# Reordering the last expert pair of the MoE pipeline across the tensor, scalar and vector engines, with the matching weight-use order

A Trainium2 kernel in raw Bass, reviewed for correctness before it was run.

## The reference

~~~python
import math
import jax, jax.numpy as jnp
from jax import lax
import numpy as np
D_MODEL = 1024
BATCH = 1
SEQ = 512
DEPTH = 1
CHUNK = 64
Q_BLOCK = 128
EPS = 1e-6
H_A = 4
DH_A = 64
W_A = H_A * 2 * DH_A
H_B = 8
DH_B = 64
W_B = H_B * DH_B
H_I = 4
D_I = 64
TOPK_MAX = 256
N_MEM = 256
H_X = 4
DH_X = D_MODEL // H_X
N_GROUPS = 4
EXP_PER_GROUP = 8
N_EXPERTS = N_GROUPS * EXP_PER_GROUP
TOP_K_INNER = 2
D_EXPERT = 512
MOE_BLOCK = 256
IN_WIDTHS = (H_A * 2 * DH_A, H_A * 2 * DH_A, H_A * 2 * DH_A, H_B * DH_B, DH_B, DH_B, H_I * D_I, D_I, H_I)
D_IN = sum(IN_WIDTHS)
IN_SPLITS = tuple(sum(IN_WIDTHS[:i + 1]) for i in range(len(IN_WIDTHS) - 1))
kernel_name = "hybrid_diff_dsa_hiermoe_block"
def rms_norm(x, g):
    xf = x.astype(jnp.float32)
    y = xf * lax.rsqrt(jnp.mean(xf * xf, axis=-1, keepdims=True) + EPS)
    return (y * g.astype(jnp.float32)).astype(x.dtype)
def alibi_slopes(n):
    return jnp.asarray([2.0 ** (-8.0 * (i + 1) / n) for i in range(n)], dtype=jnp.float32)
def to_blocks(a):
    b, s = a.shape[:2]
    a = a.reshape((b, s // Q_BLOCK, Q_BLOCK) + a.shape[2:])
    return jnp.moveaxis(a, 1, 0)
def from_blocks(o):
    o = jnp.moveaxis(o, 0, 1)
    return o.reshape((o.shape[0], o.shape[1] * o.shape[2]) + o.shape[3:])
def chunk_allowed(t, s):
    return (t[:, None] // CHUNK) >= (s[None, :] // CHUNK)
def diff_attention(q, k, v, lam, slopes):
    s_len = q.shape[1]
    pos = jnp.arange(s_len, dtype=jnp.int32)
    scale = DH_A ** -0.5
    def one_block(args):
        q_blk, t = args
        sc = jnp.einsum('bqhmd,bshmd->bhmqs', q_blk, k).astype(jnp.float32) * scale
        dist = jnp.abs(t[:, None] - pos[None, :]).astype(jnp.float32)
        sc = sc - slopes[None, :, None, None, None] * dist
        sc = jnp.where(chunk_allowed(t, pos), sc, -jnp.inf)
        p = jax.nn.softmax(sc, axis=-1)
        a = p[:, :, 0] - lam * p[:, :, 1]
        return jnp.einsum('bhqs,bshe->bqhe', a.astype(v.dtype), v)
    o = lax.map(one_block, (to_blocks(q), pos.reshape(-1, Q_BLOCK)))
    return from_blocks(o)
def dsa_attention(q, k, v, q_idx, k_idx, w_idx, slopes, k_sel):
    s_len = q.shape[1]
    pos = jnp.arange(s_len, dtype=jnp.int32)
    scale = DH_B ** -0.5
    gather = jax.vmap(lambda arr, ii: arr[ii])
    def one_block(args):
        q_blk, qi_blk, wi_blk, t = args
        dots = jnp.einsum('bqhd,bsd->bqhs', qi_blk, k_idx).astype(jnp.float32)
        isc = jnp.einsum('bqhs,bqh->bqs', jax.nn.relu(dots), wi_blk.astype(jnp.float32))
        isc = jnp.where(chunk_allowed(t, pos)[None], isc, -jnp.inf)
        top_val, top_idx = lax.top_k(isc, k_sel)
        valid = top_val > -jnp.inf
        k_g = gather(k, top_idx)
        v_g = gather(v, top_idx)
        sc = jnp.einsum('bqhd,bqkd->bhqk', q_blk, k_g).astype(jnp.float32) * scale
        dist = jnp.abs(t[None, :, None] - top_idx).astype(jnp.float32)
        sc = sc - slopes[None, :, None, None] * dist[:, None]
        sc = jnp.where(valid[:, None], sc, -jnp.inf)
        p = jax.nn.softmax(sc, axis=-1)
        return jnp.einsum('bhqk,bqkd->bqhd', p.astype(v.dtype), v_g)
    o = lax.map(one_block, (to_blocks(q), to_blocks(q_idx), to_blocks(w_idx), pos.reshape(-1, Q_BLOCK)))
    return from_blocks(o)
def memory_cross_attention(xn, memn, w_cq, w_ckv, w_co):
    b, s, d = xn.shape
    m = memn.shape[1]
    q = (xn @ w_cq).reshape(b, s, H_X, DH_X)
    k, v = jnp.split((memn @ w_ckv).reshape(m and b, m, 2, H_X, DH_X), 2, axis=2)
    k, v = k[:, :, 0], v[:, :, 0]
    sc = jnp.einsum('bshd,bmhd->bhsm', q, k).astype(jnp.float32) * (DH_X ** -0.5)
    p = jax.nn.softmax(sc, axis=-1)
    o = jnp.einsum('bhsm,bmhd->bshd', p.astype(v.dtype), v).reshape(b, s, d)
    return o @ w_co
def hier_moe(x2, w_group, b_group, w_router, b_router, w1, w3, w2):
    n, d = x2.shape
    g_logits = (x2 @ w_group).astype(jnp.float32) + b_group.astype(jnp.float32)
    p_group = jax.nn.softmax(g_logits, axis=-1)
    g_idx = jnp.argmax(g_logits, axis=-1).astype(jnp.int32)
    p_g = jnp.take_along_axis(p_group, g_idx[:, None], axis=1)[:, 0]
    e_logits = ((x2 @ w_router).astype(jnp.float32) + b_router.astype(jnp.float32)).reshape(n, N_GROUPS, EXP_PER_GROUP)
    e_in = jnp.take_along_axis(e_logits, g_idx[:, None, None], axis=1)[:, 0]
    top_p, top_i = lax.top_k(jax.nn.softmax(e_in, axis=-1), TOP_K_INNER)
    gate = p_g[:, None] * top_p / jnp.sum(top_p, axis=-1, keepdims=True)
    expert = g_idx[:, None] * EXP_PER_GROUP + top_i.astype(jnp.int32)
    flat_e = expert.reshape(-1)
    n_assign = flat_e.shape[0]
    flat_tok = jnp.repeat(jnp.arange(n, dtype=jnp.int32), TOP_K_INNER)
    flat_gate = gate.reshape(-1)
    order = jnp.argsort(flat_e)
    sorted_e = flat_e[order]
    counts = jnp.bincount(flat_e, length=N_EXPERTS).astype(jnp.int32)
    padded = (counts + MOE_BLOCK - 1) // MOE_BLOCK * MOE_BLOCK
    pad_end = jnp.cumsum(padded)
    pad_start = pad_end - padded
    start = jnp.cumsum(counts) - counts
    rank = jnp.arange(n_assign, dtype=jnp.int32) - start[sorted_e]
    dest = pad_start[sorted_e] + rank
    n_blocks = -(-n_assign // MOE_BLOCK) + N_EXPERTS
    n_slots = n_blocks * MOE_BLOCK
    slot_tok = jnp.full((n_slots,), n, dtype=jnp.int32).at[dest].set(flat_tok[order])
    slot_gate = jnp.zeros((n_slots,), jnp.float32).at[dest].set(flat_gate[order])
    block_expert = jnp.minimum(
        jnp.searchsorted(pad_end, jnp.arange(n_blocks, dtype=jnp.int32) * MOE_BLOCK, side='right'),
        N_EXPERTS - 1).astype(jnp.int32)
    x_pad = jnp.concatenate([x2, jnp.zeros((1, d), x2.dtype)], axis=0)
    def expert_block(args):
        tok, gte, e = args
        xb = x_pad[tok]
        hb = jax.nn.silu(xb @ w1[e]) * (xb @ w3[e])
        return (hb @ w2[e]) * gte[:, None].astype(x2.dtype)
    y_slots = lax.map(expert_block, (slot_tok.reshape(n_blocks, MOE_BLOCK),
                                     slot_gate.reshape(n_blocks, MOE_BLOCK), block_expert))
    y = jnp.zeros((n + 1, d), x2.dtype).at[slot_tok].add(y_slots.reshape(n_slots, d))
    return y[:n]
def setup_inputs(seed: int = 0) -> dict:
    key = jax.random.key(seed)
    ks = jax.random.split(key, 32)
    def nrm(k, shape, scale):
        return jax.random.normal(k, shape, jnp.float32) * scale
    def gain(k, shape):
        return 1.0 + 0.02 * jax.random.normal(k, shape, jnp.float32)
    L, D = DEPTH, D_MODEL
    return {
        "x": nrm(ks[0], (BATCH, SEQ, D), 1.0),
        "mem": nrm(ks[1], (BATCH, N_MEM, D), 1.0),
        "mix_norm": gain(ks[2], (L, D)),
        "w_in": nrm(ks[3], (L, D, D_IN), D ** -0.5),
        "lam_q1": nrm(ks[4], (L, DH_A), 0.1),
        "lam_k1": nrm(ks[5], (L, DH_A), 0.1),
        "lam_q2": nrm(ks[6], (L, DH_A), 0.1),
        "lam_k2": nrm(ks[7], (L, DH_A), 0.1),
        "diff_subln": gain(ks[8], (L, 2 * DH_A)),
        "w_branch_a": nrm(ks[9], (L, W_A, D), W_A ** -0.5),
        "w_branch_b": nrm(ks[10], (L, W_B, D), W_B ** -0.5),
        "w_gate": nrm(ks[11], (L, D, 2 * D), D ** -0.5),
        "b_gate": nrm(ks[12], (L, 2 * D), 0.02),
        "w_out": nrm(ks[13], (L, D, D), D ** -0.5),
        "cross_norm": gain(ks[14], (L, D)),
        "mem_norm": gain(ks[15], (L, D)),
        "w_cq": nrm(ks[16], (L, D, D), D ** -0.5),
        "w_ckv": nrm(ks[17], (L, D, 2 * D), D ** -0.5),
        "w_co": nrm(ks[18], (L, D, D), D ** -0.5),
        "ffn_norm": gain(ks[19], (L, D)),
        "w_group": nrm(ks[20], (L, D, N_GROUPS), D ** -0.5),
        "b_group": nrm(ks[21], (L, N_GROUPS), 0.01),
        "w_router": nrm(ks[22], (L, D, N_EXPERTS), D ** -0.5),
        "b_router": nrm(ks[23], (L, N_EXPERTS), 0.01),
        "w1": nrm(ks[24], (L, N_EXPERTS, D, D_EXPERT), D ** -0.5),
        "w3": nrm(ks[25], (L, N_EXPERTS, D, D_EXPERT), D ** -0.5),
        "w2": nrm(ks[26], (L, N_EXPERTS, D_EXPERT, D), D_EXPERT ** -0.5),
        "final_norm": gain(ks[27], (D,)),
    }
def reference(x, mem, mix_norm, w_in, lam_q1, lam_k1, lam_q2, lam_k2, diff_subln, w_branch_a, w_branch_b,
              w_gate, b_gate, w_out, cross_norm, mem_norm, w_cq, w_ckv, w_co, ffn_norm, w_group, b_group,
              w_router, b_router, w1, w3, w2, final_norm):
    b, s, d = x.shape
    k_sel = min(TOPK_MAX, s // 4)
    slopes_a = alibi_slopes(H_A)
    slopes_b = alibi_slopes(H_B)
    h = x
    for l in range(DEPTH):
        lambda_init = 0.8 - 0.6 * math.exp(-0.3 * l)
        xn = rms_norm(h, mix_norm[l])
        q_a, k_a, v_a, q_b, k_b, v_b, q_i, k_i, w_i = jnp.split(xn @ w_in[l], IN_SPLITS, axis=-1)
        lam = (jnp.exp(jnp.sum(lam_q1[l].astype(jnp.float32) * lam_k1[l].astype(jnp.float32)))
               - jnp.exp(jnp.sum(lam_q2[l].astype(jnp.float32) * lam_k2[l].astype(jnp.float32)))
               + lambda_init)
        y_a = diff_attention(q_a.reshape(b, s, H_A, 2, DH_A), k_a.reshape(b, s, H_A, 2, DH_A),
                             v_a.reshape(b, s, H_A, 2 * DH_A), lam, slopes_a)
        y_a = (rms_norm(y_a, diff_subln[l]) * (1.0 - lambda_init)).reshape(b, s, W_A)
        y_b = dsa_attention(q_b.reshape(b, s, H_B, DH_B), k_b, v_b,
                            q_i.reshape(b, s, H_I, D_I), k_i,
                            w_i * (H_I ** -0.5 * D_I ** -0.5), slopes_b, k_sel).reshape(b, s, W_B)
        gates = jax.nn.sigmoid((xn @ w_gate[l]).astype(jnp.float32) + b_gate[l].astype(jnp.float32)).astype(h.dtype)
        g_a, g_b = jnp.split(gates, 2, axis=-1)
        merged = g_a * (y_a @ w_branch_a[l]) + g_b * (y_b @ w_branch_b[l])
        h = h + merged @ w_out[l]
        h = h + memory_cross_attention(rms_norm(h, cross_norm[l]), rms_norm(mem, mem_norm[l]),
                                       w_cq[l], w_ckv[l], w_co[l])
        y_f = hier_moe(rms_norm(h, ffn_norm[l]).reshape(b * s, d), w_group[l], b_group[l],
                       w_router[l], b_router[l], w1[l], w3[l], w2[l])
        h = h + y_f.reshape(b, s, d)
    return rms_norm(h, final_norm)
_drawn_inputs = setup_inputs
def setup_inputs(seed=0):
    import zlib
    import numpy as np
    out = dict(_drawn_inputs(seed))
    spreads = {}
    factors = {'lam_q2': 2.759,
     'b_gate': 4.429,
     'cross_norm': 6.169,
     'mem_norm': 8.0,
     'b_group': 56.736,
     'b_router': 33.808,
     'final_norm': 9.706,
     'ffn_norm': 8.0}
    for name, (base, spread) in spreads.items():
        noise = np.random.default_rng([zlib.crc32(name.encode()), seed]).standard_normal(out[name].shape)
        drawn = base * np.exp(spread * noise) if base else spread * noise
        out[name] = __import__('jax').numpy.asarray(drawn.astype(out[name].dtype))
    for name, factor in factors.items():
        out[name] = (out[name] * factor).astype(out[name].dtype)
    return out
~~~

## The kernel before

This version passed the check below.

Parts that the change does not touch are left out, as marked.

~~~python
import math
import concourse.bass as bass
from concourse import mybir
EPS = 1e-6
D = 1024
SEQ = 512
P = 128
KT = D // P
TT = SEQ // P
CHUNK = 64
H_A, DH_A = 4, 64
H_B, DH_B = 8, 64
H_I, D_I = 4, 64
K_SEL = min(256, SEQ // 4)
N_MEM = 256
MT = N_MEM // P
H_X = 4
DH_X = D // H_X
NG, EPG = 4, 8
NE = NG * EPG
DE = 512
BLK = 64
TOPK = 2
MAX_OVER = SEQ * TOPK // (BLK + 1) + 1
N_BLOCKS = -(-(NE + MAX_OVER + 1) // 2) * 2
NQ = N_BLOCKS // 2
NOQ = NQ - NE // 2
NONE_AT = 2048
LAMBDA_INIT = 0.8 - 0.6 * math.exp(-0.3 * 0)
BIG = 1e30
TAKEN = -3e38
NROUND = K_SEL // 8
C_QA, C_KA, C_VA = 0, 512, 1024
C_QB, C_KB, C_VB = 1536, 2048, 2112
C_QI, C_KI, C_WI = 2176, 2432, 2496
def build(nc, x, mem, mix_norm, w_in, lam_q1, lam_k1, lam_q2, lam_k2, diff_subln, w_branch_a, w_branch_b,
# ... lines 37 to 39 left out
    ACT, ALU, AX = mybir.ActivationFunctionType, mybir.AluOpType, mybir.AxisListType
# ... lines 41 to 47 left out
    KB = 1024
    R_RAW = region(48 * KB)
    R_W = region(32 * KB)
    R_A = region(32 * KB)
    R_B = region(32 * KB)
    R_C = region(41 * KB)
    R_H = region(16 * KB)
    R_S = region(8 * KB - 1200)
    WORK1, DIST, ZERO = R_S, R_S + KB, R_S + 3 * KB
    small_at = [4 * KB]
    WCH = 2048
# ... lines 59 to 61 left out
    CO_PART = 1
    E_SLOTS = [R_A, R_RAW + 32 * KB, R_B, R_RAW, R_RAW + 16 * KB, R_W + 16 * KB * CO_PART, R_W + 16 * KB * (1 - CO_PART), R_B + 16 * KB, R_A + 16 * KB]
    NS = len(E_SLOTS)
# ... lines 65 to 99 left out
    RT = 1988
    rt = at("rt", [P, RT], f32, R_C, 8 * KB)
    NW = 64
# ... lines 103 to 112 left out
    XT = [at(f"XT{b}", [P, KT, P], f32, R_C, (24, 8)[b] * KB) for b in (0, 1)]
    sg = at("sg", [P, DE], f32, R_C, 20 * KB)
    Hs = at("Hs", [P, DE], f32, R_C, 22 * KB)
    HT = at("HT", [P, 4, P], f32, R_C, 28 * KB)
# ... lines 117 to 119 left out
    S = at("S", [P, SEQ], f32r, R_C, 39 * KB)
# ... lines 121 to 221 left out
    xrows = nc.dram_tensor("xrows", (SEQ, D), f32).ap()
    ps = [nc.alloc_psum_tensor(f"ps{b}", [P, 512], f32) for b in range(8)]
# ... lines 224 to 240 left out
    CH_K = 0
    chunks.append((68, [(win[:, :, C_VB:C_VB + 64], 0, KT, 0, 64), (win[:, :, C_WI:C_WI + 4], 0, KT, 64, 4)]))
    CH_VBWI = 1
    CH_QI = fm_chunk(win, C_QI)
    CH_QA = [fm_chunk(win, C_QA + 256 * j) for j in (0, 1)]
    CH_KA = [fm_chunk(win, C_KA + 256 * j) for j in (0, 1)]
    CH_VA = tm_chunks(win, C_VA)
    CH_QB = [fm_chunk(win, C_QB + 256 * j) for j in (0, 1)]
    CH_G = [fm_chunk(wg, 256 * j) for j in range(8)]
    CH_BR = []
# ... lines 251 to 254 left out
    CH_WO = [tm_chunks(wo, 512 * n) for n in (0, 1)]
    CH_CK = [fm_chunk(wckv, 256 * j) for j in range(4)]
    CH_CV = [tm_chunks(wckv, D + 512 * n) for n in (0, 1)]
    CH_CQ = [fm_chunk(wcq, 256 * j) for j in range(4)]
    CH_CO = [tm_chunks(wco, 512 * n) for n in (0, 1)]
    NCH = len(chunks)
    assert CH_CO[1] % 2 == CO_PART
    RING = 3
# ... lines 263 to 270 left out
    A_UNITS = [("A", qt, hd) for qt in range(TT) for hd in range(H_A)]
    B_UNITS = [("B", qt, pair) for qt in range(TT) for pair in range(H_B // 2)]
    UNITS = A_UNITS + B_UNITS
# ... lines 274 to 433 left out
    blk_loaded, xt_done, xt_kept, e_wused = sem("blk_loaded"), sem("xt_done"), sem("xt_kept"), sem("e_wused")
    sg_done, gg_done, h_done, turned, ht_kept = sem("sg_done"), sem("gg_done"), sem("h_done"), sem("turned"), sem("ht_kept")
    y_half, yh_kept, yl_kept, s_done = sem("y_half"), sem("yh_kept"), sem("yl_kept"), sem("s_done")
    comb_made, comb_added = sem("comb_made"), sem("comb_added")
    over_loaded, over_pe, over_act, over_dve = (sem(f"over_{n}") for n in ("loaded", "pe", "act", "dve"))
    xf_pooled = sem('xf_pooled')
    xf_stored, x_tab, x_found = sem("xf_stored"), sem("x_tab"), sem("x_found")
    diag_made, rows_made, gate_tab, gates_found = sem("diag_made"), sem("rows_made"), sem("gate_tab"), sem("gates_found")
    rows_spread = sem("rows_spread")
    cleared = sem("cleared")
    over_seen, over_clear, over_tab, over_chain = sem("over_seen"), sem("over_clear"), sem("over_tab"), sem("over_chain")
    over_found, over_x, over_link = sem("over_found"), sem("over_x"), sem("over_link")
    over_read = sem("over_read")
    u_half, out_by_root, out_rooted, out_done = (sem(n) for n in ("u_half", "out_by_root", "out_rooted", "out_done"))
    out_scaled = [sem(f"out_scaled{t}") for t in range(TT)]
    NORMS, SUM_UPTO, OUT_UPTO, NORM_NO = {}, {}, {}, {}
    roots = [0]
    for name, tiles in (("x", TT), ("ya", 1), ("mem", MT), ("h1", TT), ("h2", TT), ("out", TT)):
        NORM_NO[name] = roots[0] + 1
        roots[0] += {"x": TT // 2, "h2": TT, "out": TT // 2}.get(name, 1)
        NORMS[name] = tiles
        OUT_UPTO[name] = sum(NORMS.values())
        SUM_UPTO[name] = sum(n for a, n in NORMS.items() if a != "ya")
    T_NO = {}
    for s in steps:
        if s[0] in ("xT", "yT", "mT", "cT") or s[0] == "av" and UNITS[s[1]][0] == "B":
            T_NO[s] = len(T_NO) + 1
    def kv(qt):
        return P * (qt + 1)
    halves = [s[1] for s in steps if s[0] == "tm" and s[3] == 0]
    def used_when(n):
        if n in halves:
            return half_used, halves.index(n) + 1
        if n - 1 in halves:
            key = ("tm", n - 1, (MT if n - 1 in CH_CV else TT) - 1)
        elif n == CH_VBWI:
            key = ("vbwi",)
        elif n == CH_K:
            key = ("fm", n, 0)
        elif n in CH_BR:
            key = ("merge", n, 1, 0)
        else:
            key = ("fm", n, 1)
        return bank_full[use[key][0]], use[key][1] + 1
    MERGES = [s for s in steps if s[0] == "merge"]
    LAST_CAV = ("cav", H_X - 1, 1)
    NPAIR = NE // 2
    SEQ_W = []
    for p in range(NPAIR + 1):
        for q, c in ((p, 0), (p, 1), (p - 1, 4), (p - 1, 5), (p, 2), (p, 3)):
            if 0 <= q < NPAIR:
                SEQ_W += [(2 * q, c), (2 * q + 1, c)]
    W_AT = {ec: n for n, ec in enumerate(SEQ_W)}
    def both_used(p, c):
        return W_AT[2 * p + 1, c] + 1
    HALVED = [(0, 0), (0, 1), (0, 2), (1, 0), (1, 1)] + [(p, m) for p in (NPAIR - 2, NPAIR - 1) for m in range(3)]
    LOADS, PLACE, LAST_OF = [], {}, {}
    took = [0]
    def take_place(parts):
        slot = took[0] % NS
        took[0] += 1
        for e, c, n, start in parts:
            free_at = max([LAST_OF.get((slot, start + WCH * i), 0) for i in range(n)])
            LOADS.append((slot, start, e, c, n, free_at))
        upto = 16 * sum(load[0] == slot for load in LOADS)
        for e, c, n, start in parts:
            for i in range(n):
                PLACE[e, c + i] = slot, start + WCH * i, upto
        last = max(W_AT[e, c + n - 1] for e, c, n, _ in parts)
        for i in (0, 1):
            LAST_OF[slot, WCH * i] = last + 1
    for e, c in SEQ_W:
        if e % 2 or c % 2:
            continue
        if (e // 2, c // 2) in HALVED:
            for half in (0, 1):
                take_place([(e, c + half, 1, 0), (e + 1, c + half, 1, WCH)])
        else:
            for m in (0, 1):
                take_place([(e + m, c, 2, 0)])
    COMB = [(t, n) for t in range(TT) for n in (0, 1)]
    NC = len(COMB)
    COMB_BANK = [(6, 3, 4, 5)[i % 4] for i in range(NC)]
    def comb_bank(p, j):
        return (6, 3, 7, 1)[j % 4] if p == NPAIR - 2 and j >= NC // 2 else COMB_BANK[j]
    LAST_COMB = [(0, 0), (1, 0), (0, 1), (1, 1), (2, 0), (2, 1), (3, 0), (3, 1)]
    U_BANK = [2, 0]
    OUT_ACT = 1
    LAST_BANK = [6, 3, 1, 2, 0, 7, 4, 5]
    w1v = w1[0].rearrange("e (p k) n -> e p k n", k=8)
    w3v = w3[0].rearrange("e (p k) n -> e p k n", k=8)
    w2v = w2[0].rearrange("e (p k) n -> e p k n", k=4)
    w2v_last = w2[0].rearrange("e (k p) n -> e p k n", p=P)
    def expert_src(e, c, n):
        v = (w1v, w3v, w2v)[c // 2]
        if c >= 4 and isinstance(e, int) and e // 2 == NPAIR - 1:
            v = w2v_last
        rows = 4 if c < 4 else 2
        k = slice(rows * (c % 2), rows * (c % 2 + n))
# ... lines 533 to 542 left out
    with block:
# ... lines 544 to 619 left out
        def _(pool):
# ... lines 621 to 631 left out
            for row, second, rank in ((lane, BLK, 1), (lane2, 1, 2)):
                for half in (0, 1):
                    places = row[:, BLK * half:BLK * half + BLK].rearrange("p (x m u) -> p x m u", m=8, u=4)
                    for odd, up, base in ((0, 1, 0), (1, -1, 15)):
                        pool.iota(places[:, :, :, odd::2], pattern=[[32 * rank, 2], [up * rank, 8], [16 * rank, 2]],
                                  base=base * rank + second * half, channel_multiplier=0, allow_small_or_imprecise_dtypes=True)
            for dst, pattern, base, up in ((pairs, [[2 * BLK, NQ]], 0, 0), (odd_e, [[0, NE // 2], [1, 2]], 0, 0), (p_col, [[0, 1]], 0, 1),
                                           (tile_col, [[0, TOPK], [P, TT]], -NONE_AT, 0),
                                           (blocks_o, [[1, 2], [2, NOQ]], 0, 0)):
                pool.iota(dst[:, :], pattern=pattern, base=base, channel_multiplier=up, allow_small_or_imprecise_dtypes=True)
            pool.wait_ge(mg_low, len(MERGES))
            pool.dma_start(mrow[:, :, :], mem[0].rearrange("(t p) n -> p t n", p=P)).then_inc(mem_loaded, 16)
# ... lines 644 to 688 left out
        def _(act):
# ... lines 690 to 893 left out
                        e.then_inc(freed("cscore", hx, m), 1)
                elif kind == "ctr":
                    hx = s[1]
                    for m in range(MT):
                        p = tile_of("ctr", hx, m)
                        if hx >= 1:
                            tile_of("cav", hx - 1, 1)
                        act.activation(cpT[:, m, :], p[:, :], ACT.Copy).then_inc(freed("ctr", hx, m), 1)
                elif kind == "cav":
                    hx = s[1]
                    for m in (0, 1):
                        act.activation(oT_hi[:, 2 * hx + m, :], tile_of("cav", hx, m)[:, :], ACT.Copy).then_inc(act_hi, 1)
            act.wait_ge(route_in, 1)
            act.activation(r_gexp, r_gdif, ACT.Exp).then_inc(route_exp, 1)
            act.wait_ge(route_in, 2)
            act.activation(r_e2, r_d2, ACT.Exp).then_inc(route_exp, 1)
            def rows_kept(p):
                act.wait_ge(xt_done, p + 1)
                if p >= 2:
                    act.wait_ge(e_wused, both_used(p - 2, 3))
                act.wait_ge(gain_loaded, 16 * 6)
                for k in range(4):
                    ins = act.activation(XT[p % 2][:, k, :], ps[0][:, P * k:P * k + P], ACT.Copy, scale=gain_x[:, k:k + 1])
                ins.then_inc(xt_kept, 1)
            def hidden(p):
                act.wait_ge(turned, p + 1)
                if p:
                    act.wait_ge(e_wused, both_used(p - 1, 5))
                act.activation(HT[:, :, :], ps[3][:, :].rearrange("p (f n) -> p f n", n=P), ACT.Copy).then_inc(ht_kept, 1)
            def last_hidden(half):
                p = NPAIR - 1
                act.wait_ge(turned, p + half + 1)
                act.wait_ge(e_wused, both_used(p - 1, 5))
                act.activation(HT[:, 2 * half:2 * half + 2, :],
                               ps[U_BANK[half]][:, 0:2 * P].rearrange("p (f n) -> p f n", n=P),
                               ACT.Copy).then_inc(ht_kept, 1)
            def output(p):
                if p:
                    act.wait_ge(comb_made, NC * p)
                for n in (0, 1):
                    if n == 0:
                        act.wait_ge(y_half, p + 1)
                    else:
                        act.wait_ge(e_wused, both_used(p, 5))
                    act.activation(Yh[:, 512 * n:512 * n + 512], ps[4 + n][:, :], ACT.Copy).then_inc(yh_kept, 1)
            rows_kept(0)
            for p in range(NPAIR):
                if p:
                    hidden(p - 1)
                act.wait_ge(e_wused, both_used(p, 1))
                if p:
                    act.wait_ge(gg_done, p)
                act.activation(sg[:, :], ps[1][:, :], ACT.Sigmoid).then_inc(sg_done, 1)
                if p:
                    output(p - 1)
                if p == 0:
                    act.wait_ge(slots_done, 1)
                    for k, bank in enumerate((3, 6)):
                        act.wait_ge(rows_made, k + 1)
                        act.activation(slot_row[:, k, :], ps[bank][:, :], ACT.Copy).then_inc(rows_spread, 1)
                if p + 1 < NPAIR:
                    rows_kept(p + 1)
            n_over = act.value_load(over_i[0:1, 0:1], min_val=0, max_val=MAX_OVER)
            last_hidden(0)
            last_hidden(1)
            output(NPAIR - 1)
            with act.If(n_over > 0):
                with act.Fori(NE, n_over + NE) as i:
                    act.wait_ge(over_pe, i * 5 - (NE * 5 - 2))
                    for k in range(KT):
                        ins = act.activation(XTo[:, k, :], ps[7 * (k // 4)][:, BLK * (k % 4):BLK * (k % 4) + BLK],
                                             ACT.Copy, scale=gain_x[:, k:k + 1])
                    ins.then_inc(over_act, 1)
                    act.wait_ge(over_pe, i * 5 - (NE * 5 - 3))
                    act.activation(Gs_o[0:BLK, :], ps[1][0:BLK, :], ACT.Copy)
                    act.activation(Us_o[0:BLK, :], ps[2][0:BLK, :], ACT.Copy).then_inc(over_act, 1)
                    act.wait_ge(over_pe, i * 5 - (NE * 5 - 4))
                    act.activation(sg_o[:, :, :], ps[3][:, 0:4 * BLK].rearrange("p (f n) -> p f n", n=BLK),
                                   ACT.Sigmoid).then_inc(over_act, 1)
                    act.wait_ge(over_pe, i * 5 - (NE * 5 - 5))
                    for n in (0, 1):
                        ins = act.activation(Yo[:, 512 * n:512 * n + 512], ps[4 + n][0:BLK, :], ACT.Copy, scale=cur_f[:, 1:2])
                    ins.then_inc(over_act, 1)
            act.activation(sqr[:, 15:16], ident[:, 0:1], ACT.Sqrt)
            for t in range(TT):
                act.wait_ge(comb_added, NC * (NPAIR - 1) + LAST_COMB.index((t, 1)) + 1)
                act.wait_ge(n_sum, SUM_UPTO["h2"] + t)
                act.activation(junk_t[:, :], h[:, t, :], ACT.Square, accum_out=ss[:, t:t + 1]).then_inc(n_sum, 1)
                if t % 2 == 1:
                    root("out", slice(t - 1, t + 1), t // 2)
            act.wait_ge(out_rooted, 1)
            act.activation(h[:, OUT_ACT, :], h[:, OUT_ACT, :], ACT.Copy, scale=rs[:, OUT_ACT:OUT_ACT + 1]).then_inc(out_by_root, 1)
        @block.vector
        def _(dve):
            links = [0]
            def link(ins):
                links[0] += 1
                ins.then_inc(dve_chain, 1)
                dve.wait_ge(dve_chain, links[0])
            def tile_of(*key):
                b, n = use[key]
                dve.wait_ge(bank_full[b], n + 1)
                return ps[b]
# ... lines 997 to 1280 left out
            oh_k = r_oh2.rearrange("p (k t) e -> p k (t e)", k=TOPK)
            link(dve.tensor_tensor(oh_k, oh_k, r_tmp.rearrange("p t e -> p (t e)").unsqueeze(1).to_broadcast([P, TOPK, TT * NE]),
                                   ALU.mult))
            link(dve.tensor_reduce(slot_f[:, :], r_oh2, AX.X, ALU.add))
            wide = [P, TOPK * TT, P]
            dve.tensor_tensor(diag[:, :, :], ident[:, :].unsqueeze(1).to_broadcast(wide),
                              slot_f[:, :].unsqueeze(2).to_broadcast(wide), ALU.mult).then_inc(diag_made, 1)
            def rest_of_tables():
                wide = [P, MAX_OVER, NE]
                link(dve.tensor_tensor(r_cmp, r_end.unsqueeze(1).to_broadcast(wide),
                                       r_iota[:, 0:MAX_OVER].unsqueeze(2).to_broadcast(wide), ALU.is_le))
                link(dve.tensor_reduce(r_list[:, 1:], r_cmp, AX.X, ALU.add))
                link(dve.tensor_scalar(r_list[:, 1:], r_list[:, 1:], float(NE - 1), None, ALU.min))
                link(dve.tensor_copy(r_list[:, 0:1], r_end[:, NE - 1:NE]))
                dve.tensor_copy(over_i[:, :], r_list).then_inc(slots_done, 1)
                gate_of = g12[:, :, :].rearrange("p k t -> p (k t)")
                link(dve.tensor_copy(gate_part[0][:, :], gate_of))
                link(dve.tensor_tensor(gate_rest[:, :], gate_of, gate_part[0][:, :], ALU.subtract))
                link(dve.tensor_copy(gate_part[1][:, :], gate_rest[:, :]))
                link(dve.tensor_tensor(gate_rest[:, :], gate_rest[:, :], gate_part[1][:, :], ALU.subtract))
                link(dve.tensor_copy(gate_part[2][:, :], gate_rest[:, :]))
                pair_hots(one_pair, list(zip(by_gate, gate_part))).then_inc(gate_tab, 1)
            def rows_kept(p):
                dve.wait_ge(xt_done, p + 1)
                if p >= 2:
                    dve.wait_ge(e_wused, both_used(p - 2, 3))
                dve.tensor_tensor(XT[p % 2][:, 4:8, :], ps[7][:, :].rearrange("p (k n) -> p k n", n=P),
                                  gain_x[:, 4:8].unsqueeze(2).to_broadcast([P, 4, P]), ALU.mult).then_inc(xt_kept, 1)
            def owned(p):
                slots = pair_slots[:, p:p + 1]
                dve.tensor_scalar(S[:, :], slot_row[:, 0, :], slots, None, ALU.is_equal).then_inc(s_done, 1)
                dve.wait_ge(s_done, 2 * p + 1)
                dve.scalar_tensor_tensor(S[:, :], slot_row[:, 1, :], slots, S[:, :].bitcast(f32),
                                         ALU.is_equal, ALU.add).then_inc(s_done, 1)
            def rest(p):
                for n in (0, 1):
                    dve.wait_ge(yh_kept, 2 * p + n + 1)
                    c = slice(512 * n, 512 * n + 512)
                    dve.tensor_tensor(Yl[:, c], ps[4 + n][:, :], Yh[:, c].bitcast(f32), ALU.subtract).then_inc(yl_kept, 1)
            def add_one(no, t, n, bank):
                dve.wait_ge(comb_made, no + 1)
                if no >= NC:
                    dve.wait_ge(comb_added, no + 1 - NC // 2)
                v = h[:, t, 512 * n:512 * n + 512]
                dve.tensor_tensor(v, ps[bank][:, :], v, ALU.add).then_inc(comb_added, 1)
            def add_half(p, half):
                for j in range(NC // 2 * half, NC // 2 * (half + 1)):
                    add_one(NC * p + j, *COMB[j], comb_bank(p, j))
            def body(p):
                dve.wait_ge(sg_done, p + 1)
                dve.tensor_tensor(gg[:, :], ps[1][:, :], sg[:, :], ALU.mult).then_inc(gg_done, 1)
                if p:
                    rest(p - 1)
                if p + 1 < NPAIR:
                    rows_kept(p + 1)
                if p:
                    add_half(p - 1, 0)
                    if p + 1 < NPAIR:
                        add_half(p - 1, 1)
                dve.wait_ge(gg_done, p + 1)
                if p:
                    dve.wait_ge(turned, p)
                if p < NPAIR - 1:
                    dve.wait_ge(e_wused, both_used(p, 3))
                    dve.scalar_tensor_tensor(Hs[:, :], gg[:, :], pair_gates[:, p:p + 1], ps[2][:, :],
                                             ALU.mult, ALU.mult).then_inc(h_done, 1)
                else:
                    for half, bank in enumerate(U_BANK):
                        c = slice(DE // 2 * half, DE // 2 * half + DE // 2)
                        if half == 0:
                            dve.wait_ge(u_half, 1)
                        else:
                            dve.wait_ge(e_wused, both_used(p, 3))
                        dve.scalar_tensor_tensor(Hs[:, c], gg[:, c], pair_gates[:, p:p + 1], ps[bank][:, 0:DE // 2],
                                                 ALU.mult, ALU.mult).then_inc(h_done, 1)
                if p == NPAIR - 1:
                    add_half(p - 1, 1)
                owned(p)
            rows_kept(0)
            rest_of_tables()
            dve.wait_ge(gates_found, 1)
            dve.tensor_copy(pair_gates[:, :], ps[4][:, 0:NE // 2])
            link(dve.tensor_copy(lane_col[:, :], ps[4][:, NE // 2:NE // 2 + 1]))
            link(dve.tensor_scalar(pair_slots[:, :], pairs[:, 0:NE // 2], lane_col[:, 0:1], None, ALU.add))
            dve.wait_ge(rows_spread, TOPK)
            for p in range(NPAIR):
                body(p)
            n_over = dve.value_load(over_i[0:1, 0:1], min_val=0, max_val=MAX_OVER)
            rest(NPAIR - 1)
            with dve.If(n_over > 0):
                far_links = [0]
                def far_link(ins):
                    far_links[0] += 1
                    ins.then_inc(over_chain, 1)
                    dve.wait_ge(over_chain, far_links[0])
                dve.wait_ge(comb_added, NC * (NPAIR - 1))
                far_link(dve.memset(count_o[:, :], -1.0))
                far_link(dve.tensor_scalar(c_o[:, :], lane_col[0:BLK, :], float(BLK * NE - BLK), None, ALU.add))
                wide = [P, TOPK * TT, NOQ]
                far_link(dve.tensor_copy(slot_i[:, :], slot_f[:, :]))
                far_link(dve.tensor_scalar(low_i[:, :], slot_i[:, :], 2 * BLK - 1, None, ALU.bitwise_and))
                far_link(dve.tensor_copy(low_f[:, :], low_i[:, :]))
                far_link(dve.tensor_tensor(pair_f[:, :], slot_f[:, :], low_f[:, :], ALU.subtract))
                far_link(dve.tensor_tensor(far_pair[:, :, :], pairs[:, NE // 2:].unsqueeze(1).to_broadcast(wide),
                                           pair_f[:, :].unsqueeze(2).to_broadcast(wide), ALU.is_equal))
                pair_hots(far_pair, [(far_p, None), (far_tile, tile_col)] + list(zip(far_gate, gate_part)))
                lane_hots(lane_o, lane, low_f).then_inc(over_tab, 1)
                dve.wait_ge(over_tab, 2)
                dve.tensor_scalar(tab_o[:, 0, :], ps[0][0:BLK, 0:2 * NOQ], float(NONE_AT), None, ALU.add)
                far_link(dve.tensor_copy(tab_o[:, 1, :], ps[0][0:BLK, 2 * NOQ:4 * NOQ]))
                with dve.Fori(NE, n_over + NE) as i:
                    dve.tensor_scalar(count_o[:, :], count_o[:, :], 1.0, None, ALU.add).then_inc(over_link, 1)
                    dve.tensor_scalar(c_o[:, :], c_o[:, :], float(BLK), None, ALU.add).then_inc(over_link, 1)
                    dve.wait_ge(over_link, i * 5 - (NE * 5 - 2))
                    dve.scalar_tensor_tensor(pick_o[:, :, :], blocks_o[0:BLK, :].unsqueeze(1).to_broadcast([BLK, TOPK, 2 * NOQ]),
                                             count_o[:, 0:1], tab_o[:, :, :], ALU.is_equal, ALU.mult).then_inc(over_link, 1)
                    dve.wait_ge(over_link, i * 5 - (NE * 5 - 3))
                    dve.tensor_reduce(cur_f[:, :], pick_o[:, :, :], AX.X, ALU.add).then_inc(over_link, 1)
                    dve.wait_ge(over_link, i * 5 - (NE * 5 - 4))
                    dve.tensor_copy(cur_i[:, :], cur_f[:, 0:1]).then_inc(over_found, 1)
                    dve.tensor_scalar(S_o[:, :], slot_row[0:BLK, 0, :], c_o[:, 0:1], None, ALU.is_equal).then_inc(over_link, 1)
                    dve.wait_ge(over_link, i * 5 - (NE * 5 - 5))
                    dve.scalar_tensor_tensor(S_o[:, :], slot_row[0:BLK, 1, :], c_o[:, 0:1], S_o[:, :],
                                             ALU.is_equal, ALU.add).then_inc(over_dve, 1)
                    dve.wait_ge(over_act, i * 4 - (NE * 4 - 3))
                    dve.tensor_tensor(gg_o[:, :, :], ps[3][:, 0:4 * BLK].rearrange("p (f n) -> p f n", n=BLK),
# ... lines 1407 to 1427 left out
        def _(pe):
# ... lines 1429 to 1451 left out
            IDLE_BANK = [b for b in range(8) if b not in [use[k][0] for k in (("logits",), ("rank",), ("x_at",))]][0]
# ... lines 1453 to 1728 left out
            def transpose_rows(p):
# ... lines 1730 to 1734 left out
                ins.then_inc(xt_done, 1)
            def up(p, c, ks=range(4)):
                at_ = [PLACE[2 * p + m, c] for m in (0, 1)]
                for slot, _, upto in at_:
                    pe.wait_ge(e_loaded[slot], upto)
                for k in ks:
                    kk = 4 * (c % 2) + k
                    for m, (slot, first, _) in enumerate(at_):
# ... lines 1743 to 1745 left out
                        if k == 3:
                            ins.then_inc(e_wused, 1)
            def last_up(c):
                p = NPAIR - 1
                at_ = [PLACE[2 * p + m, c] for m in (0, 1)]
                for slot, _, upto in at_:
                    pe.wait_ge(e_loaded[slot], upto)
                for half in (0, 1):
                    h0 = DE // 2 * half
                    for k in range(4):
                        kk = 4 * (c % 2) + k
                        for m, (slot, first, _) in enumerate(at_):
# ... lines 1758 to 1761 left out
                            if k == 3 and half:
                                ins.then_inc(e_wused, 1)
                            elif kk == KT - 1 and m:
                                ins.then_inc(u_half, 1)
            def turn_last(half):
                p = NPAIR - 1
                pe.wait_ge(h_done, p + half + 1)
                for ff in (2 * half, 2 * half + 1):
                    ins = pe.transpose(ps[U_BANK[half]][:, P * (ff % 2):P * (ff % 2) + P], Hs[:, hidden_tile(ff, p)], ident[:, :])
                ins.then_inc(turned, 1)
            def turn_hidden(p):
                pe.wait_ge(h_done, p + 1)
                if 0 < p < NPAIR - 1:
                    pe.wait_ge(comb_added, NC * p)
                for ff in range(4):
                    ins = pe.transpose(ps[3][:, P * ff:P * ff + P], Hs[:, hidden_tile(ff)], ident[:, :])
                ins.then_inc(turned, 1)
            def down(p, c):
                at_ = [PLACE[2 * p + m, c] for m in (0, 1)]
                for slot, _, upto in at_:
                    pe.wait_ge(e_loaded[slot], upto)
                pe.wait_ge(ht_kept, p + 2 if (p, c) == (NPAIR - 1, 5) else p + 1)
                if c == 4 and p:
                    pe.wait_ge(comb_added, NC * p if p < NPAIR - 1 else NC * p - NC // 2)
                for n, f in [(0, 0), (1, 0), (0, 1), (1, 1)] if c == 4 else [(0, 0), (0, 1), (1, 0), (1, 1)]:
                    ff = 2 * (c - 4) + f
                    for m, (slot, first, _) in enumerate(at_):
                        rows = slice(BLK * m, BLK * m + BLK)
                        ins = pe.matmul(ps[4 + n][rows, :], HT[:, ff, rows],
                                        eraw[slot][:, first + D * f + 512 * n:first + D * f + 512 * n + 512],
                                        start=(ff == 0), stop=(ff == 3))
                        if (n, ff, m) == (0, 3, 1):
                            ins.then_inc(y_half, 1)
                        if (n, f) == (1, 1):
                            ins.then_inc(e_wused, 1)
            def combine(t, n, bank):
                o = ps[bank][:, :]
                c = slice(512 * n, 512 * n + 512)
                pe.matmul(o, S[:, P * t:P * t + P], Yh[:, c], start=True, stop=False)
                pe.matmul(o, S[:, P * t:P * t + P], Yl[:, c], start=False, stop=True).then_inc(comb_made, 1)
            def combine_half(p, half):
                pe.wait_ge(s_done, 2 * p + 2)
                pe.wait_ge(yl_kept, 2 * p + 2)
                for j in range(NC // 2 * half, NC // 2 * (half + 1)):
                    if half and comb_bank(p, j) == COMB_BANK[j]:
                        pe.wait_ge(comb_added, NC * p + j - NC // 2 + 1)
                    combine(*COMB[j], comb_bank(p, j))
            def body(p):
                pe.wait_ge(xt_kept, 2 * p + 2)
                if p:
                    pe.wait_ge(gg_done, p)
                    up(p, 0, (0, 1))
                    turn_hidden(p - 1)
                    up(p, 0, (2, 3))
                    up(p, 1)
                    down(p - 1, 4)
                    down(p - 1, 5)
                else:
                    up(p, 0)
                    up(p, 1)
                    pe.wait_ge(gate_tab, 1)
                    pair_table(ps[4][:, 0:NE // 2], one_lane, slice(0, P), by_gate)
                    pe.matmul(ps[4][:, NE // 2:NE // 2 + 1], lane[:, :], ident[:, 0:1], start=True, stop=True).then_inc(gates_found, 1)
                    pe.wait_ge(diag_made, 1)
                    for k, bank in enumerate((3, 6)):
                        pe.matmul(ps[bank][:, :], ones_f[:, :], diag[:, TT * k:TT * (k + 1), :], start=True, stop=True).then_inc(rows_made, 1)
                if p + 1 < NPAIR:
                    transpose_rows(p + 1)
                if p:
                    pe.wait_ge(h_done, p)
                if p < NPAIR - 1:
                    up(p, 2)
                else:
                    last_up(2)
                if p:
                    combine_half(p - 1, 0)
                if p == NPAIR - 1:
                    last_up(3)
                    turn_last(0)
                    pe.wait_ge(gg_done, p + 1)
                    combine_half(p - 1, 1)
                    turn_last(1)
                    return
                up(p, 3, (0, 1))
                if p:
                    combine_half(p - 1, 1)
                up(p, 3, (2, 3))
            for b in range(8):
                if bank_uses[b] and b != use["x_at",][0]:
                    pe.wait_ge(bank_free[b], bank_uses[b])
            pe.wait_ge(x_found, 1)
            transpose_rows(0)
            for p in range(NPAIR):
                body(p)
            n_over = pe.value_load(over_i[0:1, 0:1], min_val=0, max_val=MAX_OVER)
            down(NPAIR - 1, 4)
            down(NPAIR - 1, 5)
            with pe.If(n_over > 0):
                pe.sem_inc(over_pe, 1)
                pe.wait_ge(over_tab, 1)
                for k, v in enumerate(((far_p, far_tile), far_gate)):
                    for half in (0, 1):
                        c = NOQ * (2 * k + half)
                        ins = pair_table(ps[0][0:BLK, c:c + NOQ], lane_o, slice(BLK * half, BLK * half + BLK), v)
                ins.then_inc(over_tab, 1)
                with pe.Fori(NE, n_over + NE) as i:
                    pe.wait_ge(over_loaded, i * 96 - (NE * 96 - 96))
                    pe.wait_ge(over_x, i * 16 - (NE * 16 - 16))
                    for k in range(KT):
                        ins = pe.matmul(ps[7 * (k // 4)][:, BLK * (k % 4):BLK * (k % 4) + BLK], blk[0:BLK, row_tile(k)],
                                        ident[0:BLK, 0:BLK], start=True, stop=True)
                    ins.then_inc(over_pe, 1)
                    pe.wait_ge(over_act, i * 4 - (NE * 4 - 1))
                    for m in (0, 1):
                        for k in range(KT):
                            ins = pe.matmul(ps[1 + m][0:BLK, :], XTo[:, k, :], eraw[m][:, 512 * k:512 * k + 512],
                                            start=(k == 0), stop=(k == KT - 1))
                    ins.then_inc(over_pe, 1)
                    pe.wait_ge(over_act, i * 4 - (NE * 4 - 2))
                    for src, bank in ((Gs_o, 3), (Us_o, 6)):
                        for f in range(4):
                            ins = pe.matmul(ps[bank][:, BLK * f:BLK * f + BLK], src[0:BLK, hidden_tile(f)],
                                            ident[0:BLK, 0:BLK], start=True, stop=True)
                    ins.then_inc(over_pe, 1)
                    pe.wait_ge(over_dve, i * 4 - (NE * 4 - 3))
                    for ff in range(4):
                        for n in (0, 1):
                            ins = pe.matmul(ps[4 + n][0:BLK, :], HTo[:, ff, :],
                                            eraw[2][:, D * ff + 512 * n:D * ff + 512 * n + 512],
                                            start=(ff == 0), stop=(ff == 3))
                    ins.then_inc(over_pe, 1)
                    pe.wait_ge(over_act, i * 4 - (NE * 4 - 4))
# ... lines 1894 to 1905 left out
_INS = ["x", "mem", "mix_norm", "w_in", "lam_q1", "lam_k1", "lam_q2", "lam_k2", "diff_subln", "w_branch_a",
        "w_branch_b", "w_gate", "b_gate", "w_out", "cross_norm", "mem_norm", "w_cq", "w_ckv", "w_co", "ffn_norm",
        "w_group", "b_group", "w_router", "b_router", "w1", "w3", "w2", "final_norm"]
def kernel(**inputs):
# ... lines 1910 to 1914 left out
    for name in _INS:
        a = np.ascontiguousarray(inputs[name])
        arrays[f"in_{name}"] = a
        args[name] = nc.dram_tensor(f"in_{name}", a.shape, mybir.dt.from_np(a.dtype), kind="ExternalInput").ap()
    out = nc.dram_tensor("out", (1, SEQ, D), mybir.dt.float32, kind="ExternalOutput").ap()
# ... lines 1920 to 1922 left out
~~~

## The change

For the last pair of experts, the change finishes the previous pair's hidden transpose and down projection before the last pair's gate projection starts. The previous pair's outputs are then evacuated and combined earlier, between the last pair's up-projection matmuls, so less combine work stands in the tail. `SEQ_W` is permuted for that pair so that weight loads, slot reuse and `e_wused` counts follow the new matmul order. The scalar and vector engines move `output`, `rest` and the combine additions to match.

~~~diff
--- before.py
+++ after.py
@@ -479,9 +479,12 @@
     LAST_CAV = ("cav", H_X - 1, 1)
     NPAIR = NE // 2
     SEQ_W = []
     for p in range(NPAIR + 1):
-        for q, c in ((p, 0), (p, 1), (p - 1, 4), (p - 1, 5), (p, 2), (p, 3)):
+        order = [(p, 0), (p, 1), (p - 1, 4), (p - 1, 5), (p, 2), (p, 3)]
+        if p == NPAIR - 1:
+            order = order[2:4] + order[0:2] + order[4:]
+        for q, c in order:
             if 0 <= q < NPAIR:
                 SEQ_W += [(2 * q, c), (2 * q + 1, c)]
     W_AT = {ec: n for n, ec in enumerate(SEQ_W)}
     def both_used(p, c):
@@ -939,13 +942,15 @@
             rows_kept(0)
             for p in range(NPAIR):
                 if p:
                     hidden(p - 1)
+                if p == NPAIR - 1:
+                    output(p - 1)
                 act.wait_ge(e_wused, both_used(p, 1))
                 if p:
                     act.wait_ge(gg_done, p)
                 act.activation(sg[:, :], ps[1][:, :], ACT.Sigmoid).then_inc(sg_done, 1)
-                if p:
+                if 0 < p < NPAIR - 1:
                     output(p - 1)
                 if p == 0:
                     act.wait_ge(slots_done, 1)
                     for k, bank in enumerate((3, 6)):
@@ -1326,18 +1331,22 @@
             def add_half(p, half):
                 for j in range(NC // 2 * half, NC // 2 * (half + 1)):
                     add_one(NC * p + j, *COMB[j], comb_bank(p, j))
             def body(p):
+                if p == NPAIR - 1:
+                    rest(p - 1)
+                    add_half(p - 1, 0)
                 dve.wait_ge(sg_done, p + 1)
                 dve.tensor_tensor(gg[:, :], ps[1][:, :], sg[:, :], ALU.mult).then_inc(gg_done, 1)
-                if p:
+                if 0 < p < NPAIR - 1:
                     rest(p - 1)
                 if p + 1 < NPAIR:
                     rows_kept(p + 1)
-                if p:
-                    add_half(p - 1, 0)
-                    if p + 1 < NPAIR:
+                    if p:
+                        add_half(p - 1, 0)
                         add_half(p - 1, 1)
+                else:
+                    add_half(p - 1, 1)
                 dve.wait_ge(gg_done, p + 1)
                 if p:
                     dve.wait_ge(turned, p)
                 if p < NPAIR - 1:
@@ -1352,10 +1361,8 @@
                         else:
                             dve.wait_ge(e_wused, both_used(p, 3))
                         dve.scalar_tensor_tensor(Hs[:, c], gg[:, c], pair_gates[:, p:p + 1], ps[bank][:, 0:DE // 2],
                                                  ALU.mult, ALU.mult).then_inc(h_done, 1)
-                if p == NPAIR - 1:
-                    add_half(p - 1, 1)
                 owned(p)
             rows_kept(0)
             rest_of_tables()
             dve.wait_ge(gates_found, 1)
@@ -1807,8 +1814,24 @@
                         pe.wait_ge(comb_added, NC * p + j - NC // 2 + 1)
                     combine(*COMB[j], comb_bank(p, j))
             def body(p):
                 pe.wait_ge(xt_kept, 2 * p + 2)
+                if p == NPAIR - 1:
+                    turn_hidden(p - 1)
+                    down(p - 1, 4)
+                    down(p - 1, 5)
+                    pe.wait_ge(gg_done, p)
+                    up(p, 0)
+                    combine_half(p - 1, 0)
+                    up(p, 1)
+                    pe.wait_ge(h_done, p)
+                    last_up(2)
+                    combine_half(p - 1, 1)
+                    last_up(3)
+                    turn_last(0)
+                    pe.wait_ge(gg_done, p + 1)
+                    turn_last(1)
+                    return
                 if p:
                     pe.wait_ge(gg_done, p)
                     up(p, 0, (0, 1))
                     turn_hidden(p - 1)
@@ -1828,21 +1851,11 @@
                 if p + 1 < NPAIR:
                     transpose_rows(p + 1)
                 if p:
                     pe.wait_ge(h_done, p)
-                if p < NPAIR - 1:
-                    up(p, 2)
-                else:
-                    last_up(2)
+                up(p, 2)
                 if p:
                     combine_half(p - 1, 0)
-                if p == NPAIR - 1:
-                    last_up(3)
-                    turn_last(0)
-                    pe.wait_ge(gg_done, p + 1)
-                    combine_half(p - 1, 1)
-                    turn_last(1)
-                    return
                 up(p, 3, (0, 1))
                 if p:
                     combine_half(p - 1, 1)
                 up(p, 3, (2, 3))
~~~

## The check

The check is the build for the chip, then a run in the instruction-level simulator with its race detector on. The run must end, and the outputs must be finite and agree with the reference within bounds. The ways it can end:

A. it passes
B. a data race: two accesses to the same memory (SBUF, PSUM or DRAM) that nothing orders, a PSUM bank conflict among them
C. a semaphore race: a wait that different increments can meet, or an increment or clear that is not ordered with a wait and can change what the wait sees
D. deadlock or hang: instructions wait on each other for ever, whether the build finds the cycle, the simulator stops, or the run times out
E. NaN or inf turns up in an output or on the way
F. wrong values: finite, but they differ from the reference by more than the check allows
G. a read of memory that was never written or still holds another tile's data, or an access out of bounds
H. the build refuses the kernel: no space, an operand or instruction that the hardware rules do not allow, or a check of the builder such as low-precision accumulation
I. the chip stops the program with an error

## The review, before the run

Numbers: NPAIR = 16, NC = 8, so the changed trip is p = 15. It finishes pair 14 and starts pair 15.

**Weight order.** For p = 15, `SEQ_W` becomes (14,4), (14,5), (15,0), (15,1), (15,2), (15,3). The tensor engine runs `down(14,4)`, `down(14,5)`, `up(15,0)`, `up(15,1)`, `last_up(2)`, `last_up(3)`, with two `e_wused` increments each. The counts agree. `LOADS`, `PLACE` and `free_at` derive from the same list, so each slot still waits on an earlier use.

**Deadlock.** `turn_hidden(14)` needs `h_done` 15 and `comb_added` 112, both supplied by the vector engine's body(14). The scalar engine runs `hidden(14)`, then `output(14)` (needs `comb_made` 112, `y_half` 15, `both_used(14,5)`), all before its wait for `both_used(15,1)`. The vector engine runs `rest(14)` before waiting for `sg_done` 16. So `yl_kept` reaches 30 and `combine_half(14,0)` proceeds. `combine_half(14,1)` needs `comb_added` 113 and 114, which `add_half(14,0)` gives before gg. `turn_last(0)` needs `h_done` 16, which follows `add_half(14,1)` and `u_half`. No cycle found.

**Banks 4 and 5.** `combine_half(14,0)` overwrites them after `yl_kept` 30, and the vector engine's `rest` itself follows `yh_kept`. `down(15,4)` waits for `comb_added` 116. Safe.

**Bank 3.** The transpose follows `comb_added` 112, the scalar read is covered by `ht_kept` 15, and j = 5 waits for 114. Safe.

**Bank 6.** j = 4 waits for `comb_added` 113. Safe.

**Banks 0, 2 and 7.** `last_up(2)` follows `h_done` 15 (reads of bank 2) and `xt_kept` 32 (reads of banks 0 and 7). Safe.

**S, Yh, Yl, HT.** `owned(15)` still follows `add_half(14,1)`. `output(14)` waits for `comb_made` 112. `last_hidden` waits for `both_used(14,5)`. Safe.

**Bank 1: the place that deserves the least trust.** `comb_bank` is unchanged: for p = 14 and j >= 4 it returns `(6, 3, 7, 1)[j % 4]`, so j = 7 writes `ps[1]`. Bank 1 also holds pair 15's gate product, accumulated by `up(15,0)` and `up(15,1)`. The scalar engine reads it in `act.activation(sg[:, :], ps[1][:, :], ACT.Sigmoid)`. The vector engine reads it in `dve.tensor_tensor(gg[:, :], ps[1][:, :], sg[:, :], ALU.mult)`.

The old code put `pe.wait_ge(gg_done, p + 1)` in front of `combine_half(p - 1, 1)`. That wait for 16 is what released bank 1. The new code runs `last_up(2)`, `combine_half(p - 1, 1)`, `last_up(3)`, `turn_last(0)`, and only then that wait, where it guards only `turn_last(1)`.

The other waits before j = 7 do not replace it:
- `gg_done` 15, before `up(15,0)`, covers pair 14's gate only.
- `s_done` 30 and `yl_kept` 30 come from work before gg(15).
- `comb_added` 113 and 114 come from `add_half(14,0)`, which the vector engine runs before it waits for `sg_done` 16.
- j = 6 and j = 7 have no wait of their own, because `comb_bank(p, j) == COMB_BANK[j]` is false there (7 against 4, 1 against 5).
- `e_loaded` follows the weight DMAs. The scalar loop shown issues none, and these waits carry no order from its sigmoid.

Thus the `start=True` matmul into the whole of bank 1 is unordered with both reads of pair 15's gate. `last_up(2)` and six combine matmuls stand in between, so the reads may well finish first and the numbers may look right. That is timing and not an order, and a race detector should report it. On the chip, the Trainium skill's page "PSUM — Partial Sum Buffer" says accesses by two engines to one bank and quadrant at the same time are a collision error with bad data.

**Numerics and shapes** are unchanged: each `h` tile receives its additions in the same order.

A 5%, B 87%, C 2%, D 2%, E 0.5%, F 2%, G 0.5%, H 0.5%, I 0.5%.

Forecast: B

## The result

The version failed with a data race.

~~~text
PsumBankConflict: PSUM bank conflict (core 0): PE WRITE(ps1) and the earlier Activation READ(ps1) both use PSUM bank 1, partitions 0-31, and nothing orders them: the earlier instruction is Activation instruction #557 and engine PE is only synchronized with Activation instructions through #556. Two engines may not access one 2048-byte PSUM bank within the same 32-partition quadrant at the same time, reads included and whether or not their bytes overlap (here partitions 0-127 on Activation and 0-127 on PE): the bank is one single-ported RAM per partition and the hardware does not arbitrate. On trn2 the NEFF runs to completion and NRT reports TRAINIUM_NC_ERROR_TYPE_PSUM_COLLISION (NRT_EXEC_COMPLETED_WITH_ERR, code 1004), a colliding read can return corrupted data and a colliding Activation or DVE write is mostly dropped; measured for every pairing of a PE write, an Activation read or write and a DVE read or write in one block, clean across quadrants and across banks. Order the two with a semaphore wait, or put them on different banks. (neuron-cc's scheduler fences such pairs, in a pass concourse does not run; Tile serializes the accesses to each PSUM bank.)
Prior Instruction I-2011 : ACT Activation wait:S[gg_done]>=15 out=[dt.float32@sg_112_set:[[512, 128], [1, 512]]] in=[dt.float32@ps1_set:[[512, 128], [1, 512]], 0, 1, 0] func=ActivationFunctionType.Sigmoid  update:S[sg_done]++1
Current Instruction I-9052 :  PE Matmult out=[dt.float32@ps1_set:[[512, 128], [1, 512]]] in=[dt.float32r@Yh_116_set+512:[[1024, 128], [1, 512]], dt.float32r@S_118_set+384:[[512, 128], [1, 128]]] start_tensor_calc=True stop_tensor_calc=False tile_size=(128, 128) tile_position=(0, 0) 
~~~

## The repair

A later version passed the same check. Against the failing version:

~~~diff
--- before.py
+++ after.py
@@ -1819,22 +1819,22 @@
                     turn_hidden(p - 1)
                     down(p - 1, 4)
                     down(p - 1, 5)
                     pe.wait_ge(gg_done, p)
                     up(p, 0)
                     combine_half(p - 1, 0)
                     up(p, 1)
                     pe.wait_ge(h_done, p)
                     last_up(2)
+                    pe.wait_ge(gg_done, p + 1)
                     combine_half(p - 1, 1)
                     last_up(3)
                     turn_last(0)
-                    pe.wait_ge(gg_done, p + 1)
                     turn_last(1)
                     return
                 if p:
                     pe.wait_ge(gg_done, p)
                     up(p, 0, (0, 1))
                     turn_hidden(p - 1)
                     up(p, 0, (2, 3))
                     up(p, 1)
                     down(p - 1, 4)
~~~

## Which parts matter

Each of these was run through the same check:

- only the part of the repair at lines 1828 to 1828 (from `combine_half(p - 1, 1)`) of the failing version: passed the check
- only the part of the repair at lines 1831 to 1831 (from `pe.wait_ge(gg_done, p + 1)`) of the failing version: failed with a data race, as before

## Why

The fault is in the tensor engine's new branch `if p == NPAIR - 1:`. With NPAIR = 16 that is p = 15. It runs `up(p, 0)`, `combine_half(p - 1, 0)`, `up(p, 1)`, `pe.wait_ge(h_done, p)`, `last_up(2)` and then `combine_half(p - 1, 1)`. The line `pe.wait_ge(gg_done, p + 1)` comes only after `last_up(3)` and `turn_last(0)`.

Bank 1 has two uses here. `up(15, 0)` and `up(15, 1)` leave the gate product of pair 15 there. The scalar engine reads it for `sg`, and the vector engine reads it for `gg`. `combine_half(14, 1)` then takes j = 4 to 7. For p = NPAIR - 2 and j >= NC // 2, `comb_bank` returns `(6, 3, 7, 1)[j % 4]`, so j = 7 writes all of `ps[1]`.

The tool's message names this pair:
- The tensor engine's instruction reads `S` at +384, so t = 3, and `Yh` at +512, so n = 1. That is COMB entry 7, and `start_tensor_calc=True` makes it the first matmul of that combine.
- The scalar instruction is a Sigmoid on `ps1` that waits for `gg_done` >= 15. The code writes that wait as `act.wait_ge(gg_done, p)`, so p = 15.

No wait reached before j = 7 covers that read. `gg_done` 15 speaks of pair 14. `comb_added` 113 and 114 are supplied by `add_half(14, 0)`, which the vector engine runs before it waits for `sg_done` 16. The last scalar instruction that `yl_kept` 30 covers is the one that gives `yh_kept` 30, the second copy of `output(14)`. That copy is the activation written just before the sigmoid. This fits "only synchronized with Activation instructions through #556", the sigmoid being #557.

In the old order waits that cover this read stood in front of the second combine half. `turn_last(0)` waits for `h_done` 16, which the vector engine gives only after gg of pair 15, and the explicit `gg_done` wait followed. The new vector order puts `add_half(14, 1)` ahead of that `h_done`, so the combine had to move ahead of `turn_last(0)`. The `gg_done` wait stayed behind.

The repair inserts `pe.wait_ge(gg_done, p + 1)` before `combine_half(p - 1, 1)`. The sixteenth increment comes from the vector engine's read of bank 1, and that instruction waits for `sg_done` 16 from the sigmoid. One wait therefore orders both readers ahead of the write. It adds no cycle: the sigmoid needs `both_used(15, 1)` and `output(14)`, and gg also needs `add_half(14, 0)`. The tensor-engine work behind these is already issued above the new wait.

The runs of parts decide. The inserted line alone passed. Removing the later wait alone failed as before. The removed line is redundant where it stood: `turn_last(1)` waits for `h_done` 17, which already follows gg. The inserted line is a real ordering and cures the fault, rather than silencing the check.

The tool stopped at the scalar read. That gg's read of bank 1 was equally unordered follows from the code but was not reported. How often the accesses would truly overlap is not shown.

## On a chip

It would be a real hazard: the skill page on PSUM says two engines in one bank and quadrant at once are not arbitrated, raise `PSUM_COLLISION` with status 1004, and mostly give the reader wrong data. If the matmul ran before a read altogether, the gate would be computed from combine output. Whether the timing would bring this about in this kernel was not run; `last_up(2)` and six combine matmuls lie in between.

## The review in hindsight

The review named the fault and the letter. The deciding step was to evaluate `comb_bank` for p = 14, which put j = 7 on `ps[1]`, and then to test each earlier wait with its value. It saw that `comb_added` 113 and 114 come from work placed before the vector engine's wait for `sg_done` 16, and that j = 6 and 7 have no wait of their own.

One statement is too strong: "That wait for 16 is what released bank 1." In the old order `turn_last(0)` stood before that wait and already required `h_done` 16. The vector engine gives this only after `dve.wait_ge(gg_done, p + 1)`. The explicit wait was therefore implied there. The review did not mention that moving the combine ahead of `turn_last(0)` gave up this second protection as well. The verdict is unaffected.

## What to carry to other kernels

When work is moved earlier on one engine, list the waits it used to stand behind, implied ones included, and for each hazard they covered check what still orders it at the new place. Evaluate bank-choosing functions for the special trip: an exceptional bank may be shared with the data now in flight. A wait does not protect what its engine issues before it, so it must move with the write it guards. On PSUM the order must cover every reader on another engine of the same bank and 32-partition quadrant, because the hardware does not arbitrate.
